# A change to a kernel

A Trainium2 kernel in raw Bass. Each change is traced through the code before it is run; then its result is given, and at the end why.

## The inputs

From the reference program:

~~~python
D_MODEL = 1024
BATCH = 1
SEQ = 256
DEPTH = 1
DEC_BATCH = 8
DEC_SEQ = 16
PAST_LEN = 256
CHUNK = 64
META = 16
HEAD_DIM = 64
MIX_WIDTH = D_MODEL
FOX_WIDTH = MIX_WIDTH // 2
FOX_HEADS = FOX_WIDTH // HEAD_DIM
DIFF_WIDTH = MIX_WIDTH - FOX_WIDTH
DIFF_HEADS = DIFF_WIDTH // (2 * HEAD_DIM)
N_IN = 3 * FOX_WIDTH + FOX_HEADS + 3 * DIFF_WIDTH
SPLITS = [int(i) for i in np.cumsum([FOX_WIDTH, FOX_WIDTH, FOX_WIDTH, FOX_HEADS, DIFF_WIDTH, DIFF_WIDTH, DIFF_WIDTH])[:-1]]
ROPE_THETA = 10000.0
Q_BLOCK = 128
N_EXPERTS = 32
TOP_K = 4
D_FF = D_MODEL
SWIGLU_LIMIT = 7.0
SWIGLU_ALPHA = 1.702
MOE_BLOCK = 128
RMS_EPS = 1e-6
FORGET_BIAS_INIT = 3.0
GAIN_NOISE = 0.01
LAMBDA_STD = 0.1
ROUTER_BIAS_STD = 0.01
BIAS_STD = 0.01
kernel_name = 'fox_diff_hybrid_stream_step'
F32 = jnp.float32
_drawn_inputs = setup_inputs
def setup_inputs(seed: int = 0) -> dict:
    key = jax.random.key(seed)
    ks = iter(jax.random.split(key, 32))
    def normal(shape, scale=1.0):
        return scale * jax.random.normal(next(ks), shape, F32)
    def gain(shape):
        return 1.0 + GAIN_NOISE * normal(shape)
    return {
        'x_prompt': normal((BATCH, SEQ, D_MODEL)),
        'x_sample': normal((DEC_BATCH, DEC_SEQ, D_MODEL)),
        'cache_fox_k': normal((DEPTH, DEC_BATCH, PAST_LEN, FOX_HEADS, HEAD_DIM)),
        'cache_fox_v': normal((DEPTH, DEC_BATCH, PAST_LEN, FOX_HEADS, HEAD_DIM)),
        'cache_fox_logf': jax.nn.log_sigmoid(FORGET_BIAS_INIT + normal((DEPTH, DEC_BATCH, PAST_LEN, FOX_HEADS))),
        'cache_diff_k': normal((DEPTH, DEC_BATCH, PAST_LEN, DIFF_HEADS, 2 * HEAD_DIM)),
        'cache_diff_v': normal((DEPTH, DEC_BATCH, PAST_LEN, DIFF_HEADS, 2 * HEAD_DIM)),
        'meta_tokens': normal((META, D_MODEL)),
        'attn_norm': gain((DEPTH, D_MODEL)),
        'w_in': normal((DEPTH, D_MODEL, N_IN), D_MODEL ** -0.5),
        'b_forget': FORGET_BIAS_INIT + normal((DEPTH, FOX_HEADS), 0.1),
        'fox_q_norm': gain((DEPTH, HEAD_DIM)),
        'fox_k_norm': gain((DEPTH, HEAD_DIM)),
        'diff_q_norm': gain((DEPTH, HEAD_DIM)),
        'diff_k_norm': gain((DEPTH, HEAD_DIM)),
        'lambda_q1': normal((DEPTH, HEAD_DIM), LAMBDA_STD),
        'lambda_k1': normal((DEPTH, HEAD_DIM), LAMBDA_STD),
        'lambda_q2': normal((DEPTH, HEAD_DIM), LAMBDA_STD),
        'lambda_k2': normal((DEPTH, HEAD_DIM), LAMBDA_STD),
        'diff_out_norm': gain((DEPTH, 2 * HEAD_DIM)),
        'w_out': normal((DEPTH, MIX_WIDTH, D_MODEL), MIX_WIDTH ** -0.5),
        'ffn_norm': gain((DEPTH, D_MODEL)),
        'w_router': normal((DEPTH, D_MODEL, N_EXPERTS), D_MODEL ** -0.5),
        'b_router': normal((DEPTH, N_EXPERTS), ROUTER_BIAS_STD),
        'w_gate_up': normal((DEPTH, N_EXPERTS, D_MODEL, 2 * D_FF), D_MODEL ** -0.5),
        'b_gate_up': normal((DEPTH, N_EXPERTS, 2 * D_FF), BIAS_STD),
        'w_down': normal((DEPTH, N_EXPERTS, D_FF, D_MODEL), D_FF ** -0.5),
        'b_down': normal((DEPTH, N_EXPERTS, D_MODEL), BIAS_STD),
    }
def setup_inputs(seed=0):
    import zlib
    import numpy as np
    out = dict(_drawn_inputs(seed))
    spreads = {}
    factors = {'fox_q_norm': 8.0,
     'fox_k_norm': 5.135,
     'diff_k_norm': 3.351,
     'b_gate_up': 8.0,
     'b_down': 8.0}
    for name, (base, spread) in spreads.items():
        noise = np.random.default_rng([zlib.crc32(name.encode()), seed]).standard_normal(out[name].shape)
        drawn = base * np.exp(spread * noise) if base else spread * noise
        out[name] = __import__('jax').numpy.asarray(drawn.astype(out[name].dtype))
    for name, factor in factors.items():
        out[name] = (out[name] * factor).astype(out[name].dtype)
    return out
~~~

## The kernel

This version passes the check below. Parts that the changes do not touch are left out, as marked.

~~~python
import concourse.bass as bass
from concourse import mybir
from contextlib import ExitStack
F32 = mybir.dt.float32
I32 = mybir.dt.int32
U32 = mybir.dt.uint32
ACT = mybir.ActivationFunctionType
ALU = mybir.AluOpType
AX = mybir.AxisListType
D = 1024
META, SEQ, BATCH_D, NEW, PAST = 16, 256, 8, 16, 256
HD = 64
FOX_H, DIFF_H = 8, 4
W = 512
E, TOPK, FF = 32, 4, 1024
P = 128
KC = D // P
EPS = 1e-6
LAM_INIT = 0.8 - 0.6
NEG = -1.0e30
TILES = [(0, META), (META, P), (META + P, P), (META + 2 * P, P)]
NTOK = META + SEQ + P
NKEY_P = META + SEQ
NKEY_S = META + PAST + NEW
SLOTS = 64
PAIRS = E // 2
CHUNKS_OVER = 3 * P // SLOTS - 1
PIECES = 12
RING = 8
SLOT_W = 2048
# ... lines 31 to 37 stand in the diff
    c = {}
# ... lines 39 to 44 stand in the diff
    before = ((i[:, None] < i[None, :]) * 1.0).astype(np.float32)
    c["ones"] = np.ones((P, P))
    c["iota"] = np.tile(np.arange(64.0), (P, 1))
    h, m, q = i // 32, (i // 16) % 2, i % 16
    c["own"] = ((32 * h + q)[:, None] == i[None, :]) * 1.0
    c["maps"] = np.stack([m == 0, m == 1], 1) * 1.0
    c["cumul"] = -1.0 * (i[:, None] <= np.arange(130)[None, :])
    s = np.zeros((P, NKEY_S))
# ... lines 53 to 69 left out
def build(nc, io, out):
    ctx = ExitStack()
    with ctx:
        arena_t = ctx.enter_context(nc.sbuf_tensor("arena", [P, 53200], F32))
        arena = arena_t[:, :]
        psum = ctx.enter_context(nc.psum_tensor("psum", [P, 8 * 512], F32))
        banks = [psum[:, 512 * i:512 * (i + 1)] for i in range(8)]
        def sem(name):
            return ctx.enter_context(nc.semaphore(name))
        def at(off, n):
            return arena[:, off:off + n]
        def at3(off, a, b):
            return at(off, a * b).rearrange("p (a b) -> p a b", a=a)
        def slot(s, n=1):
            return at(s * SLOT_W, n * SLOT_W)
# ... lines 85 to 87 left out
        C = {}
# ... lines 89 to 92 left out
        consts_all = at(base, cur - base)
        bs = at(base + sum(n for k, n in CONSTS[:[k for k, _ in CONSTS].index("cumul")]), 128)
        def take(n):
            nonlocal cur
            cur += n
            return cur - n
        gcol = at(take(20), 20)
        gcol_x = at(take(8), 8)
        lf0 = cur
# ... lines 102 to 113 stand in the diff
        oT = at3(hn0, 8, 3 * P)
        o_rows = at(hn0 + 8 * 3 * P, P)
        a0 = cur
        qT = [at3(a0, 4, SEQ), at3(a0 + 1024, 4, SEQ)]
        kT = [at3(a0 + 2048, 4, NTOK), at3(a0 + 3648, 4, NTOK)]
        qS = [at(a0 + 5248 + 1024 * g, 1024).rearrange("p (j b c) -> p j b c", j=4, b=8) for g in range(2)]
        V = at(a0 + 7296, 2048).rearrange("p (t g n) -> p t g n", t=2, g=2)
        v3 = [at(a0 + 9344 + 1024 * i, 1024).rearrange("p (g n) -> p g n", g=2) for i in range(2)]
# ... lines 122 to 127 left out
        t0 = a0 + 11392
# ... lines 129 to 131 left out
        zo = [at(t0 + 2048 - 512 * i, 512) for i in range(2)]
        rb = at(t0 + 2560, 512)
        gains = at3(t0 + 3072, 4, HD)
        lamv = at3(t0 + 3328, 4, HD)
        rot = at(t0 + 3584, 256).rearrange("p (t c h) -> p t c h", t=4, c=2)
        ss8 = at3(t0 + 3840, 2, 8)
        vecs = at(a0 + 2048, 128)
# ... lines 139 to 145 stand in the diff
        XT = [at3(a0 + 6144 + 1024 * i, 8, P) for i in range(2)]
        w_rt = at3(a0 + 7168, 8, E)
        XTr = [XT[0], at3(a0 + 8192, 8, P), XT[0]]
        tg, tl, sg, ta = [[at(a0 + 8192 + 512 * j + 256 * i, 256) for i in range(2)] for j in range(4)]
        act = at(a0 + 10240, FF)
        act_rows = act.rearrange("s (q p) -> s p q", q=8)
        actT = at3(a0 + 11264, 8, P)
# ... lines 153 to 161 left out
        M = at3(lf0 + 192, 3, E)
# ... lines 163 to 168 left out
        before = at(hn0 + 2800, P)
        ovf = at(hn0 + 2928, 80)
        ovo = at(hn0 + 3008, 80)
        ovm = at(hn0 + 3088, 16)
# ... lines 173 to 178 stand in the diff
            ("actT_done", "actT_a", "actT_v", "down_done", "rows_a", "rows_v")]
        s_x = [sem(f"s_x{t}") for t in range(4)]
        s_win = [sem(f"s_win{b}") for b in range(6)]
        s_wout = sem("s_wout")
        ring_in = [sem(f"ring_in{i}") for i in range(RING)]
        s_ck, s_cv = [sem("s_ck0"), sem("s_ck1")], [sem("s_cv0"), sem("s_cv1")]
        s_v3 = [sem("s_v3_0"), sem("s_v3_1")]
        s_lfc, s_lfn, s_lfout = sem("s_lfc"), sem("s_lfn"), sem("s_lfout")
        s_store = [sem("s_store0"), sem("s_store1")]
        s_vout = sem("s_vout")
        s_xr, s_wrt, s_bdn, s_bgu = sem("s_xr"), sem("s_wrt"), sem("s_bdn"), sem("s_bgu")
        s_bef, bs_ready = sem("s_bef"), sem("bs_ready")
        gates_ready, selg_ready, h_rc = sem("gates_ready"), sem("selg_ready"), sem("h_rc")
        cum_done, ncs_ready, lfT_done = sem("cum_done"), sem("ncs_ready"), sem("lfT_done")
        s_yout = sem("s_yout")
        v_step, a_step, g_step = sem("v_step"), sem("a_step"), sem("g_step")
        sq_done, ms_done, rt_done, xn_done = sem("sq_done"), sem("ms_done"), sem("rt_done"), sem("xn_done")
        vec_T, gcol_done, xT_done, hnT_a, hnT_v = sem("vec_T"), sem("gcol_done"), sem("xT_done"), sem("hnT_a"), sem("hnT_v")
        z_done, z_sq, z_ms, z_rt, z_read, z_out, z_copied = [sem(n) for n in
            ("z_done", "z_sq", "z_ms", "z_rt", "z_read", "z_out", "z_copied")]
        z_scaled, z_T, zT_copied, ff_done = sem("z_scaled"), sem("z_T"), sem("zT_copied"), sem("ff_done")
        gain_ready, zero_ready, meta_v = sem("gain_ready"), sem("zero_ready"), sem("meta_v")
        lg_v, lg_a, lf_ready, lam_v, lam_a, comb_ready = [sem(n) for n in
            ("lg_v", "lg_a", "lf_ready", "lam_v", "lam_a", "comb_ready")]
        kc_T, kc_v, kc_a, kc_g = sem("kc_T"), sem("kc_v"), sem("kc_a"), sem("kc_g")
        scored, maxed, exped, normed, turned, turn_copied, mixed, mix_copied = [sem(n) for n in
            ("scored", "maxed", "exped", "normed", "turned", "turn_copied", "mixed", "mix_copied")]
        o_sq, o_ms, o_rt = sem("o_sq"), sem("o_ms"), sem("o_rt")
        o_done, y_added, h_sq, h_ms, h_rt, h_n = [sem(n) for n in ("o_done", "y_added", "h_sq", "h_ms", "h_rt", "h_n")]
        h_T, hT_a, hT_v, logit_done, top_done, gate_done, route_done = [sem(n) for n in
            ("h_T", "hT_a", "hT_v", "logit_done", "top_done", "gate_done", "route_done")]
        rank_done, table_done = sem("rank_done"), sem("table_done")
        sel_ready, selT_done, selT_copied, xg_done, xg_a, xg_v, piece_done = [sem(n) for n in
            ("sel_ready", "selT_done", "selT_copied", "xg_done", "xg_a", "xg_v", "piece_done")]
        glu_ready, sig_ready, act_ready, scat_done = [sem(n) for n in
            ("glu_ready", "sig_ready", "act_ready", "scat_done")]
        e_step, p_step = sem("e_step"), sem("p_step")
        BLOCKS = [(512, "k", 0), (1024, "v", 0), (2056, "k", 1), (0, "q", 0), (1544, "q", 1), (2568, "v", 1)]
# ... lines 217 to 224 left out
        def rows_of(u):
            bi, _, _, t = units[u]
# ... lines 227 to 290 left out
        def over_blocks(eng, body):
# ... lines 292 to 300 left out
                        eng.nop()
                eng.nop()
# ... lines 303 to 331 stand in the diff
                             ).then_inc(s_lfc, 16)
            def load_cache(b, kv):
                i = b % 2
                for g, name in enumerate(("cache_fox_", "cache_diff_")):
                    sp.dma_start(cache[i][:, 2 * g + "kv".index(kv)],
                                 io[name + kv][0, b].rearrange("(t p) h d -> p t (h d)", p=P)
# ... lines 338 to 344 left out
            for u, (bi, kind, g, t) in enumerate(units):
                r0, n = TILES[t]
                name = ("fox_", "diff_")[g] + kind
                if kind != "q":
                    dst = (out[name + "_p"][0, 0, r0:r0 + n].rearrange("r h d -> r (h d)") if t < 3 else
                           out[name + "_s"][0].rearrange("b i h d -> (b i) (h d)"))
                if kind == "k":
                    sp.wait_ge(z_out, upto(is_n, u + 1))
                    sp.dma_start(dst, zo[upto(is_o, u) % 2][rows_of(u)]).then_inc(s_store[upto(is_o, u) % 2], 16)
                elif kind == "v":
                    sp.wait_ge(z_copied, u + 1 - upto(is_n, u + 1))
# ... lines 356 to 367 stand in the diff
                    sp.dma_start(out["fox_logf_s"][0].rearrange("b i h -> (b i) h"), lf[:, 3]).then_inc(s_lfout, 16)
                    sp.wait_ge(s_lfout, 64)
                    sp.dma_start(lf_new[META:META + NEW], out["fox_logf_s"][0].rearrange("b i h -> i b h")).then_inc(s_lfn, 16)
                for bi in [b for b in range(6) if last_of(b) == u + 1]:
                    sp.wait_ge(z_done, u + 1)
                    if bi < 2:
                        for s in (2 * bi, 2 * bi + 1):
# ... lines 375 to 377 left out
                    elif bi < 5:
                        sp.dma_start(piece_slot(bi), piece_src(0, bi - LEAD)).then_inc(ring_in[bi], 16)
# ... lines 380 to 382 left out
            sp.wait_ge(meta_v, 4)
# ... lines 384 to 396 left out
            for t in range(2):
                sp.dma_start(y[:, t], io["x_prompt"][0, P * t:P * (t + 1), :]).then_inc(s_xr, 16)
            sp.dma_start(y[:, 2], io["x_sample"].rearrange("b i n -> (b i) n")).then_inc(s_xr, 16)
            sp.wait_ge(mixed, NA)
            sp.dma_start(w_rt, io["w_router"][0].rearrange("(k p) e -> p k e", p=P)).then_inc(s_wrt, 16)
# ... lines 402 to 426 left out
            for hf in range(2):
                cols = slice(512 * hf, 512 * hf + 512)
                sp.wait_ge(y_added, y_main + 5 + hf)
                sp.dma_start(out["y_sample"].rearrange("b i n -> (b i) n")[:, cols], y[:, 2, cols]).then_inc(s_yout, 16)
# ... lines 431 to 445 left out
        def _(g_):
            steps = [0]
            def link(ins):
# ... lines 449 to 454 stand in the diff
            for u, (bi, kind, g, t) in enumerate(units):
                if kind == "v" or g == 0:
                    continue
                n = TILES[t][1]
                o = upto(is_o, u)
                rw = rows_of(u)
                zv = zg[rw].rearrange("p (h c d) -> p h c d", h=8, c=2)
# ... lines 462 to 471 left out
                nc.gpsimd.tensor_tensor(ov[:, :, 1], ov[:, :, 1], bv[:, :, 1], ALU.add).then_inc(z_out, 1)
# ... lines 473 to 505 left out
            def build_sel(u, pair, at_, r=None):
# ... lines 507 to 516 left out
                for t in range(3):
                    for x in range(2):
                        cols = slice(SLOTS * x, SLOTS * (x + 1))
                        last = nc.gpsimd.tensor_scalar(sel[u][:, t, cols], C["iota"], pRK[u][:, t, x:x + 1], None, ALU.is_equal)
# ... lines 521 to 525 left out
                for t in range(3):
                    for x in range(2):
                        cols = slice(SLOTS * x, SLOTS * (x + 1))
                        last = nc.gpsimd.tensor_scalar(selg[u][:, t, cols], C["iota"], pRK[u][:, t, x:x + 1],
                                                       pG[u][:, t, x:x + 1], ALU.is_equal, ALU.mult)
# ... lines 531 to 544 left out
        def _(ac):
            steps = [0]
            def link(ins):
# ... lines 548 to 576 stand in the diff
                m = upto(is_n, u)
                bank = banks[2 + m % 2][:, :].rearrange("p (j r) -> p j r", j=4)
                ac.wait_ge(z_T, m + 1)
                if kind == "k":
                    nc.scalar.activation(kT[g][:, :, r0:r0 + n], bank[:, :, 0:n], ACT.Copy).then_inc(zT_copied, 1)
                elif t < 3:
                    nc.scalar.activation(qT[g][:, :, P * (t - 1):P * t], bank, ACT.Copy).then_inc(zT_copied, 1)
# ... lines 584 to 591 left out
            for u, (bi, kind, g, t) in enumerate(units):
                n = TILES[t][1]
                rw = rows_of(u)
                z = z_bank(u)[rw, :]
                m = upto(is_n, u)
                ac.wait_ge(z_done, u + 1)
                if kind != "v":
# ... lines 599 to 605 stand in the diff
                    late.append(u)
                else:
                    if t in (1, 2):
                        dst = V[:, t - 1, g]
                    else:
# ... lines 611 to 622 stand in the diff
                ac.wait_ge(kc_T, 2 * s + 2)
                if s == 1:
                    for i in range(2):
# ... lines 626 to 628 left out
                nc.scalar.activation(kTc[s % 2][:, :, P:2 * P],
                                     banks[5][:, :].rearrange("p (j r) -> p j r", j=4), ACT.Copy).then_inc(kc_a, 1)
            def exps(i):
# ... lines 632 to 636 left out
                if x["where"] == "p":
                    for a in range(2):
                        last = nc.scalar.activation(probs2[i % 3][:, a, 0:x["nk"]], S_pair(i)[:, a, 0:x["nk"]], ACT.Exp,
                                                    bias=stat[:, 12 + c + a:13 + c + a],
                                                    accum_out=stat[:, 18 + c + a:19 + c + a])
# ... lines 642 to 645 left out
            def turn_evac(i):
# ... lines 647 to 658 left out
                if x["where"] == "p":
                    src, dst = banks[4][:, 0:384], pT2[i % 2][:, 0]
                else:
                    src, dst = banks[2 + i % 2][:, 0:384], pT[i % 2].rearrange("p j r -> p (j r)")
                nc.scalar.activation(dst[:, 0:P * nf], src[:, 0:P * nf], ACT.Copy)
                nc.scalar.activation(dst[0:nr, 2 * P:3 * P], src[0:nr, 2 * P:3 * P], ACT.Copy).then_inc(turn_copied, 1)
            def square_rows(i):
# ... lines 666 to 671 left out
                nc.scalar.activation(osq, banks[6 + i % 2][:, 0:P], ACT.Square,
                                     accum_out=stat[:, n % 2:n % 2 + 1]).then_inc(o_sq, 1)
# ... lines 674 to 724 left out
            def gathered(at_, u):
                ac.wait_ge(xg_done, at_(2, 1))
                for k in range(4):
                    last = nc.scalar.activation(XT[u][:, k], banks[6][:, P * k:P * (k + 1)], ACT.Copy,
                                                scale=gcol_x[:, k:k + 1])
                last.then_inc(xg_a, 1)
            def pair(at_, u, next_at=None):
                for n in range(4):
                    ac.wait_ge(glu_ready, at_(4, n + 1))
                    nc.scalar.activation(sg[n % 2], tg[n % 2], ACT.Sigmoid, scale=1.702).then_inc(sig_ready, 1)
# ... lines 735 to 737 left out
                nc.scalar.activation(actT[:, 0:4], banks[4].rearrange("p (c s) -> p c s", c=4), ACT.Copy).then_inc(actT_a, 1)
                ac.wait_ge(selT_done, at_(1, 1))
                nc.scalar.activation(gT, banks[3][:, 0:384], ACT.Copy).then_inc(selT_copied, 1)
                ac.wait_ge(down_done, at_(1, 1))
                nc.scalar.activation(rows[:, 0:512], banks[0], ACT.Copy).then_inc(rows_a, 1)
            ac.wait_ge(s_gx, 16)
# ... lines 744 to 752 left out
        def _(ve):
            steps = [0]
            def link(ins):
                steps[0] += 1
                ins.then_inc(v_step, 1)
# ... lines 758 to 806 stand in the diff
                n = TILES[t][1]
                m = upto(is_n, u)
                rw = rows_of(u)
# ... lines 810 to 816 stand in the diff
                                              ss8[rw, 1].unsqueeze(2).to_broadcast([n, 8, HD]), ALU.mult)
                ins.then_inc(z_read, 1)
                ve.wait_ge(z_read, m + 1)
# ... lines 820 to 822 left out
                if g == 0:
                    o = upto(is_o, u)
                    free_zo(ve, u, o)
                    dst = zo[o % 2]
                else:
                    dst = zg
                ins = nc.vector.tensor_tensor(dst[rw].rearrange("p (h d) -> p h d", h=8),
                                              zn[rw].rearrange("p (h d) -> p h d", h=8),
                                              gains[rw, gi:gi + 1].to_broadcast([n, 8, HD]), ALU.mult)
                if g == 0:
                    ins.then_inc(z_out, 1)
                    ve.wait_ge(z_out, m + 1)
                    nc.vector.tensor_copy(stat[:, 9:10], stat[:, 8:9]).then_inc(z_scaled, 1)
                else:
# ... lines 837 to 849 stand in the diff
                    for i in range(2):
                        ve.wait_ge(s_store[i], 16 * stores_on(NU, i))
# ... lines 852 to 855 left out
            def maxes(i):
# ... lines 857 to 859 left out
                if x["where"] == "p":
                    S = S_pair(i)
                    k0 = META + P * x["qt"]
# ... lines 863 to 865 left out
                else:
                    S = banks[i % 2]
                    k0 = META + PAST
                    if x["g"] == 0:
                        link(nc.vector.tensor_tensor(S[:, k0:k0 + NEW], S[:, k0:k0 + NEW], C["smask"], ALU.add))
# ... lines 871 to 873 left out
                nc.vector.tensor_reduce(out_, src, AX.X, ALU.max, negate=True).then_inc(maxed, 1)
            def norms(i):
# ... lines 876 to 878 left out
                if x["where"] == "s":
                    pr = probs[i % 3][:, 0:x["nk"]]
                    link(nc.vector.reciprocal(stat[:, c:c + 1], stat[:, c:c + 1]))
                    nc.vector.tensor_scalar(pr, pr, stat[:, c:c + 1], None, ALU.mult).then_inc(normed, 1)
# ... lines 883 to 982 left out
                link(nc.vector.tensor_scalar(M[:, t], C["iota"][:, 0:E], ix[:, 0:1], None, ALU.is_equal))
                for j in range(1, TOPK):
                    ins = nc.vector.scalar_tensor_tensor(out=M[:, t], in0=C["iota"][:, 0:E], scalar=ix[:, j:j + 1],
                                                         in1=M[:, t], op0=ALU.is_equal, op1=ALU.add)
# ... lines 987 to 996 left out
                nc.vector.tensor_scalar(GT[:, t], C["iota"][:, 0:E], ix[:, 0:1], g4[:, 0:1], ALU.is_equal, ALU.mult)
                for j in range(1, TOPK):
                    ins = nc.vector.tensor_scalar(tmp[j - 1], C["iota"][:, 0:E], ix[:, j:j + 1], g4[:, j:j + 1],
                                                  ALU.is_equal, ALU.mult)
# ... lines 1001 to 1046 left out
            def pair(at_, u, next_at=None):
# ... lines 1048 to 1079 left out
                for n in range(6):
                    t, hf = n // 2, n % 2
                    cols = slice(512 * hf, 512 * hf + 512)
                    ve.wait_ge(scat_done, at_(6, n + 1))
                    nc.vector.tensor_tensor(y[:, t, cols], banks[4 + n % 2], y[:, t, cols], ALU.add).then_inc(y_added, 1)
            ve.wait_ge(s_gx, 16)
# ... lines 1086 to 1090 left out
                ve.wait_ge(s_yout, at_(48, 64 - 48 * PAIRS))
                pair(at_, 0)
            over_blocks(ve, over)
# ... lines 1094 to 1116 stand in the diff
                m = upto(is_n, u)
                pe.wait_ge(z_out, m + 1)
# ... lines 1119 to 1126 left out
            for u, (bi, kind, g, t) in enumerate(units):
                r0, n = TILES[t]
                if u == meta0:
                    pe.wait_ge(s_win[5], 16)
                    for k in range(8):
                        for b, block_ in enumerate(META_BLOCKS):
                            wv = slot(2 * block_, 2).rearrange("p (k n) -> p k n", k=8)
                            last = mm(banks[7][32 * b:32 * b + META, :], hnT[:, k, 0:META], wv[:, k],
                                      start=(k == 0), stop=(k == 7))
                            if k == 7:
                                last.then_inc(z_done, 1)
# ... lines 1138 to 1143 stand in the diff
                        if is_n(units[i]):
                            pe.wait_ge(z_read, upto(is_n, i + 1))
                        else:
# ... lines 1147 to 1165 stand in the diff
            pe.wait_ge(lf_ready, 3)
            pe.wait_ge(comb_ready, 1)
# ... lines 1168 to 1469 left out
    arrays, io, out = {}, {}, {}
    consts, rot, before = constants()
# ... lines 1472 to 1474 left out
        io[name] = nc.dram_tensor(f"in_{name}", a.shape, mybir.dt.from_np(a.dtype), kind="ExternalInput").ap()
# ... lines 1476 to 1480 left out
~~~

## The check

Each version is built for the chip and then run in the instruction-level simulator with its race detector on. The run must end, and the outputs must be finite and agree with the reference within bounds. A version can fail by a data race, a semaphore race, a deadlock, NaN or inf, wrong values, a read of memory that it has not written, or a refusal by the build. The simulator fills memory that was never written with NaN and refuses most reads of bytes that still belong to an earlier tile.

## Change 1, to the kernel above

~~~diff
--- before.py
+++ after.py
@@ -31,7 +31,9 @@
 PIECE_W = 4096
 LEAD = 2
 Y_BASE = 6
-CONSTS = [("ident", 128), ("eye4", 32), ("smask", 16), ("ones", 128), ("iota", 64), ("own", 128), ("maps", 2),
+X_ORDER = (1, 2, 3, 0)
+LOG_UNIT = 4
+CONSTS = [("ident", 128), ("eye4", 32), ("pick", 8), ("smask", 16), ("ones", 128), ("iota", 64), ("own", 128), ("maps", 2),
           ("cumul", 130), ("cumul_s", 288), ("offs", 8), ("causal", 128), ("chunk", 128)]
 def constants():
     import numpy as np
@@ -39,6 +41,7 @@
     i = np.arange(P)
     c["ident"] = np.eye(P)
     c["eye4"] = np.tile(np.eye(E), (4, 1))
+    c["pick"] = np.tile(np.eye(E)[:, 0:8], (4, 1))
     c["causal"] = np.where(i[None, :] > i[:, None], NEG, 0.0)
     c["chunk"] = np.where(i[None, :] // 64 > i[:, None] // 64, NEG, 0.0)
     c["smask"] = np.where(np.arange(NEW)[None, :] > (i % NEW)[:, None], NEG, 0.0)
@@ -102,12 +105,12 @@
         lf_cache = at(take(128), 128).rearrange("p (t b h) -> p t b h", t=2, b=8)
         lf_new = at3(take(64), 8, 8)
         lf = at3(take(32), 4, 8)
-        w_ff = at3(take(64), 8, 8)
-        nb_ff = at(take(2), 2)
+        take(66)
         ncs = at(lf0, NKEY_S)
         comb = C["own"]
         b_rt = at(take(32), 32)
         stat = at(take(48), 48)
+        xeps = stat[:, 36:40]
         nc0 = take(NKEY_P)
         hnT = at3(take(8 * NTOK), 8, NTOK)
         hn0 = cur - 8 * NTOK
@@ -139,7 +142,11 @@
         junk = at(t0, 1024)
         xs = [at(14 * SLOT_W + 1024 * t, 1024) for t in range(4)]
         cache = [at((12 + 2 * i) * SLOT_W, 4096).rearrange("p (s t n) -> p s t n", s=4, t=2) for i in range(2)]
-        ffv, ffl, nc_p = at(t0 + 2560, NTOK), at(t0 + 1024, NTOK), at(nc0, NKEY_P)
+        nc_p = at(nc0, NKEY_P)
+        w_ff = at3(a0 + 9344, 8, 32)
+        ffc = at(a0 + 9600, NTOK)
+        ffv, ffl = at3(a0 + 10000, 4, 8), at3(a0 + 10032, 4, 8)
+        b_ff = at(a0 + 10064, 8)
         osq = C["cumul_s"][:, 0:P]
         y = at3(a0, 3, D)
         x2n = at3(a0 + 3072, 3, D)
@@ -173,6 +180,9 @@
         junk2 = act
         ident = C["ident"]
         s_const, s_rot, s_small, s_wff = sem("s_const"), sem("s_rot"), sem("s_small"), sem("s_wff")
+        s_ident, s_win0b, s_bff, wff_zero = sem("s_ident"), sem("s_win0b"), sem("s_bff"), sem("wff_zero")
+        ff_copied, ffn_done, ncp_done, x_scale = sem("ff_copied"), sem("ffn_done"), sem("ncp_done"), sem("x_scale")
+        s_gains = sem("s_gains")
         s_gx = sem("s_gx")
         s_vec, o_turned, o_copied, h_done = sem("s_vec"), sem("o_turned"), sem("o_copied"), sem("h_done")
         actT_done, actT_a, actT_v, down_done, rows_a, rows_v = [sem(n) for n in
@@ -303,29 +313,37 @@
             eng.nop()
         @block.sync
         def _(sp):
-            sp.dma_start(xs[0][0:META], io["meta_tokens"][:, :]).then_inc(s_x[0], 16)
+            sp.dma_start(ident, io["consts"][:, 0:P]).then_inc(s_ident, 16)
             for t in range(2):
                 sp.dma_start(xs[1 + t], io["x_prompt"][0, P * t:P * (t + 1), :]).then_inc(s_x[1 + t], 16)
             sp.dma_start(xs[3], io["x_sample"].rearrange("b i n -> (b i) n")).then_inc(s_x[3], 16)
-            sp.dma_start(consts_all, io["consts"][:, :]).then_inc(s_const, 16)
-            for i, (name, n) in enumerate((("attn_norm", 8), ("ffn_norm", 8), ("diff_out_norm", 1))):
-                sp.dma_start(vecs[8 * i:8 * i + n], io[name][0].rearrange("(k p) -> k p", p=P)).then_inc(s_vec, 16)
-            sp.dma_start(gcol_x, io["ffn_norm"][0].rearrange("(p k) -> p k", p=P)).then_inc(s_gx, 16)
             def load_w_in(bi):
                 c0 = BLOCKS[bi][0]
                 sp.dma_start(slot(2 * bi, 2).rearrange("p (k n) -> p k n", k=8),
                              io["w_in"][0, :, c0:c0 + W].rearrange("(k p) n -> p k n", p=P)).then_inc(s_win[bi], 16)
+            def load_first(k0, arrived):
+                c0 = BLOCKS[0][0]
+                sp.dma_start(slot(k0 // 4).rearrange("p (k n) -> p k n", k=4),
+                             io["w_in"][0, P * k0:P * (k0 + 4), c0:c0 + W].rearrange("(k p) n -> p k n", p=P)
+                             ).then_inc(arrived, 16)
+            load_first(0, s_win[0])
+            load_first(4, s_win0b)
+            for j in range(8):
+                sp.dma_start(xs[0][META * j:META * (j + 1)], io["meta_tokens"][:, :]).then_inc(s_x[0], 16)
+            load_w_in(1)
+            sp.dma_start(consts_all[:, P:], io["consts"][:, P:]).then_inc(s_const, 16)
             with nc.allow_non_contiguous_dma(reason="eight columns of w_in"):
-                sp.dma_start(nb_ff[0:8, 0:1], io["b_forget"][0].rearrange("(h o) -> h o", o=1)).then_inc(s_wff, 16)
-                sp.dma_start(w_ff, io["w_in"][0, :, 1536:1544].rearrange("(k p) n -> p k n", p=P)).then_inc(s_wff, 16)
-            load_w_in(0)
-            for i, name in enumerate(("fox_q_norm", "fox_k_norm", "diff_q_norm", "diff_k_norm")):
-                sp.dma_start(gains[:, i], io[name][0].partition_broadcast(P)).then_inc(s_small, 16)
+                sp.wait_ge(wff_zero, 1)
+                sp.dma_start(w_ff[:, :, 0:8], io["w_in"][0, :, 1536:1544].rearrange("(k p) n -> p k n", p=P)
+                             ).then_inc(s_wff, 16)
+            sp.dma_start(b_ff, io["b_forget"][0].partition_broadcast(P)).then_inc(s_bff, 16)
             for i, name in enumerate(("lambda_q1", "lambda_k1", "lambda_q2", "lambda_k2")):
                 sp.dma_start(lamv[:, i], io[name][0].partition_broadcast(P)).then_inc(s_small, 16)
             sp.dma_start(rot.rearrange("p t c h -> p (t c h)"), io["rot"][:, :]).then_inc(s_rot, 16)
+            load_w_in(2)
+            sp.dma_start(gcol_x, io["ffn_norm"][0].rearrange("(p k) -> p k", p=P)).then_inc(s_gx, 16)
             sp.dma_start(b_rt, io["b_router"][0].partition_broadcast(P)).then_inc(s_small, 16)
-            for bi in range(1, 6):
+            for bi in range(3, 6):
                 load_w_in(bi)
             for t in range(2):
                 sp.dma_start(lf_cache[:, t], io["cache_fox_logf"][0, :, P * t:P * (t + 1)].rearrange("b p h -> p b h")
@@ -356,12 +374,13 @@
                     src = V[:, t - 1, g] if t in (1, 2) else zo[upto(is_o, u) % 2][rows_of(u)]
                     which = s_vout if t in (1, 2) else s_store[upto(is_o, u) % 2]
                     sp.dma_start(dst, src).then_inc(which, 16)
-                if u == 0:
+                if u == 2:
                     sp.wait_ge(xT_done, 4)
+                    sp.wait_ge(sq_done, 2)
                     load_cache(1, "k")
                     load_cache(1, "v")
                 if u == 6:
-                    sp.wait_ge(lf_ready, 2)
+                    sp.wait_ge(lf_ready, 1)
                     for t_ in range(3):
                         r0, n = TILES[t_]
                         sp.dma_start(out["fox_logf_p"][0, 0, r0:r0 + n], lf[0:n, t_]).then_inc(s_lfout, 16)
@@ -449,6 +468,7 @@
                 steps[0] += 1
                 ins.then_inc(g_step, 1)
                 g_.wait_ge(g_step, steps[0])
+            nc.gpsimd.memset(w_ff.rearrange("p k n -> p (k n)"), 0.0).then_inc(wff_zero, 1)
             for g in range(2):
                 nc.gpsimd.memset(at(a0 + 5248 + 1024 * g, 1024), 0.0).then_inc(zero_ready, 1)
             g_.wait_ge(s_rot, 16)
@@ -548,29 +568,44 @@
                 steps[0] += 1
                 ins.then_inc(a_step, 1)
                 ac.wait_ge(a_step, steps[0])
+            for i, (name, n) in enumerate((("attn_norm", 8), ("ffn_norm", 8), ("diff_out_norm", 1))):
+                ac.dma_start(vecs[8 * i:8 * i + n], io[name][0].rearrange("(k p) -> k p", p=P)).then_inc(s_vec, 16)
+            for i, name in enumerate(("fox_q_norm", "fox_k_norm", "diff_q_norm", "diff_k_norm")):
+                ac.dma_start(gains[:, i], io[name][0].partition_broadcast(P)).then_inc(s_gains, 16)
             ac.wait_ge(gain_ready, 1)
-            for t in range(4):
-                n = TILES[t][1]
-                ac.wait_ge(s_x[t], 16)
-                link(nc.scalar.activation(junk[0:n], xs[t][0:n], ACT.Square, accum_out=stat[0:n, t:t + 1]))
-            nc.scalar.activation(stat[:, 8:9], stat[:, 8:9], ACT.Square).then_inc(sq_done, 1)
-            ac.wait_ge(ms_done, 1)
-            nc.scalar.activation(stat[:, 4:8], stat[:, 0:4], ACT.Sqrt).then_inc(rt_done, 1)
             ac.wait_ge(vec_T, 1)
             nc.scalar.activation(gcol[:, 0:17], banks[0][:, 480:497], ACT.Copy).then_inc(gcol_done, 1)
             ac.wait_ge(gcol_done, 1)
-            for t in range(4):
+            def hn_evac(t):
                 r0, n = TILES[t]
-                ac.wait_ge(xT_done, t + 1)
+                ac.wait_ge(xT_done, X_ORDER.index(t) + 1)
                 for k in range(4):
                     last = nc.scalar.activation(hnT[:, k, r0:r0 + n], banks[2 * t][:, P * k:P * k + n], ACT.Copy,
                                                 scale=gcol[:, k:k + 1])
                 last.then_inc(hnT_a, 1)
-            for f, i in ((ACT.Exp, 1), (ACT.Ln, 2)):
-                ac.wait_ge(lg_v, i)
-                nc.scalar.activation(ffl[0:8], ffl[0:8], f).then_inc(lg_a, 1)
-            ac.wait_ge(lam_v, 1)
-            nc.scalar.activation(stat[:, 10:12], stat[:, 10:12], ACT.Exp).then_inc(lam_a, 1)
+            def x_squares(t):
+                ac.wait_ge(s_x[t], 16 if t else 128)
+                return nc.scalar.activation(junk if t else xs[0], xs[t], ACT.Square, accum_out=stat[:, t:t + 1])
+            for t in (1, 2, 3):
+                hn_evac(t)
+            for t in (1, 2, 3):
+                link(x_squares(t))
+            nc.scalar.activation(stat[:, 8:9], stat[:, 8:9], ACT.Square).then_inc(sq_done, 1)
+            ac.wait_ge(ms_done, 1)
+            nc.scalar.activation(stat[:, 5:8], stat[:, 1:4], ACT.Sqrt).then_inc(rt_done, 1)
+            def meta_rows():
+                hn_evac(0)
+                link(x_squares(0))
+                nc.scalar.activation(stat[:, 45:46], stat[:, 45:46], ACT.Square).then_inc(sq_done, 1)
+                ac.wait_ge(ms_done, 2)
+                nc.scalar.activation(stat[:, 4:5], stat[:, 0:1], ACT.Sqrt).then_inc(rt_done, 1)
+            def log_gates():
+                for f, i in ((ACT.Exp, 1), (ACT.Ln, 2)):
+                    ac.wait_ge(lg_v, i)
+                    nc.scalar.activation(ffl, ffl, f).then_inc(lg_a, 1)
+                    if i == 1:
+                        ac.wait_ge(lam_v, 1)
+                        nc.scalar.activation(stat[:, 10:12], stat[:, 10:12], ACT.Exp).then_inc(lam_a, 1)
             def zT_evac(u):
                 bi, kind, g, t = units[u]
                 r0, n = TILES[t]
@@ -599,7 +634,7 @@
                     if m >= 1:
                         ac.wait_ge(z_ms, m)
                     if m == 0:
-                        ac.wait_ge(hnT_v, 4)
+                        ac.wait_ge(x_scale, 1)
                     nc.scalar.activation(sq[rw], z, ACT.Square).then_inc(z_sq, 1)
                     ac.wait_ge(z_ms, m + 1)
                     nc.scalar.activation(ss8[rw, 1], ss8[rw, 0], ACT.Sqrt).then_inc(z_rt, 1)
@@ -611,12 +646,16 @@
                         o = upto(is_o, u)
                         free_zo(ac, u, o)
                         dst = zo[o % 2][rw]
-                    nc.scalar.activation(dst, z, ACT.Copy).then_inc(z_copied, 1)
+                    nc.scalar.activation(dst, z, ACT.Copy, scale=stat[rw, t:t + 1]).then_inc(z_copied, 1)
                     if t == 0:
                         for i in range(2):
-                            nc.scalar.activation(v3[i][0:META, g], z, ACT.Copy).then_inc(meta_v, 1)
+                            nc.scalar.activation(v3[i][0:META, g], z, ACT.Copy, scale=stat[rw, t:t + 1]).then_inc(meta_v, 1)
                 while late and late[0] <= u - 2:
                     zT_evac(late.pop(0))
+                if u == 1:
+                    meta_rows()
+                if u == LOG_UNIT:
+                    log_gates()
             while late:
                 zT_evac(late.pop(0))
             def kc_evac(s):
@@ -758,49 +797,70 @@
                 ve.wait_ge(v_step, steps[0])
             link(nc.vector.memset(stat, 1.0))
             nc.vector.tensor_copy(stat[:, 9:10], stat[:, 8:9]).then_inc(gain_ready, 1)
-            ve.wait_ge(sq_done, 1)
-            nc.vector.tensor_scalar(stat[:, 0:4], stat[:, 0:4], 1.0 / D, EPS, ALU.mult, ALU.add).then_inc(ms_done, 1)
-            ve.wait_ge(rt_done, 1)
-            link(nc.vector.reciprocal(stat[:, 0:4], stat[:, 4:8]))
-            for t in range(4):
-                n = TILES[t][1]
-                nc.vector.tensor_scalar(xs[t][0:n], xs[t][0:n], stat[0:n, t:t + 1], None, ALU.mult).then_inc(xn_done, 1)
             ve.wait_ge(gcol_done, 1)
-            for t in range(4):
+            def hn_evac(t):
                 r0, n = TILES[t]
-                ve.wait_ge(xT_done, t + 1)
+                ve.wait_ge(xT_done, X_ORDER.index(t) + 1)
                 for k in range(4):
                     last = nc.vector.tensor_scalar(hnT[:, 4 + k, r0:r0 + n], banks[2 * t + 1][:, P * k:P * k + n],
                                                    gcol[:, 4 + k:5 + k], None, ALU.mult)
                 last.then_inc(hnT_v, 1)
-            ve.wait_ge(s_small, 16 * 9)
+            def x_scales(n_, c):
+                cols = slice(c[0], c[-1] + 1)
+                ve.wait_ge(sq_done, n_)
+                nc.vector.tensor_scalar(stat[:, cols], stat[:, cols], 1.0 / D, EPS, ALU.mult, ALU.add).then_inc(ms_done, 1)
+                ve.wait_ge(ms_done, n_)
+                link(nc.vector.tensor_scalar(xeps[:, cols], stat[:, cols], EPS, None, ALU.mult))
+                ve.wait_ge(rt_done, n_)
+                link(nc.vector.reciprocal(stat[:, cols], stat[:, 4 + c[0]:5 + c[-1]]))
+                nc.vector.tensor_copy(stat[:, 9:10], stat[:, 8:9]).then_inc(x_scale, 1)
+            for t in (1, 2, 3):
+                hn_evac(t)
+            x_scales(1, (1, 2, 3))
+            ve.wait_ge(s_gains, 16 * 4)
             for i in (0, 2):
                 link(nc.vector.tensor_scalar(gains[:, i], gains[:, i], HD ** -0.5, None, ALU.mult))
-            ve.wait_ge(ff_done, 1)
-            v, a = ffv[0:8], ffl[0:8]
-            link(nc.vector.tensor_scalar(v, banks[6][0:8, 0:NTOK], nb_ff[0:8, 0:1], None, ALU.add))
-            link(nc.vector.tensor_scalar(a, v, -1.0, None, ALU.mult))
-            nc.vector.tensor_tensor(a, a, v, ALU.min).then_inc(lg_v, 1)
-            ve.wait_ge(lg_a, 1)
-            nc.vector.tensor_scalar(a, a, 1.0, None, ALU.add).then_inc(lg_v, 1)
-            ve.wait_ge(lg_a, 2)
-            link(nc.vector.tensor_scalar(v, v, 0.0, None, ALU.min))
-            link(nc.vector.tensor_tensor(a, a, v, ALU.subtract))
-            nc.vector.tensor_tensor_scan(nc_p[0:8], a[:, 0:NKEY_P], a[:, 0:NKEY_P], 0.0, ALU.add, ALU.bypass
-                                         ).then_inc(lf_ready, 1)
-            ve.wait_ge(lf_ready, 1)
-            link(nc.vector.tensor_copy(nc_p[32:40], nc_p[0:8]))
-            for i in range(2):
-                link(nc.vector.tensor_tensor(lamv[:, 2 * i], lamv[:, 2 * i], lamv[:, 2 * i + 1], ALU.mult))
-                link(nc.vector.tensor_reduce(stat[:, 10 + i:11 + i], lamv[:, 2 * i], AX.X, ALU.add))
-            nc.vector.tensor_copy(stat[:, 9:10], stat[:, 8:9]).then_inc(lam_v, 1)
-            ve.wait_ge(lam_a, 1)
-            link(nc.vector.tensor_tensor(stat[:, 11:12], stat[:, 11:12], stat[:, 10:11], ALU.subtract))
-            link(nc.vector.tensor_scalar(stat[:, 11:12], stat[:, 11:12], -LAM_INIT, None, ALU.add))
-            link(nc.vector.tensor_scalar(gcol[:, 16:17], gcol[:, 16:17], 1.0 - LAM_INIT, None, ALU.mult))
-            link(nc.vector.scalar_tensor_tensor(out=C["maps"][:, 0:1], in0=C["maps"][:, 1:2], scalar=stat[:, 11:12],
-                                                in1=C["maps"][:, 0:1], op0=ALU.mult, op1=ALU.add))
-            nc.vector.tensor_scalar(comb, comb, C["maps"][:, 0:1], None, ALU.mult).then_inc(comb_ready, 1)
+            def lambdas():
+                ve.wait_ge(s_small, 16 * 5)
+                for i in range(2):
+                    link(nc.vector.tensor_tensor(lamv[:, 2 * i], lamv[:, 2 * i], lamv[:, 2 * i + 1], ALU.mult))
+                    link(nc.vector.tensor_reduce(stat[:, 10 + i:11 + i], lamv[:, 2 * i], AX.X, ALU.add))
+                nc.vector.tensor_copy(stat[:, 9:10], stat[:, 8:9]).then_inc(lam_v, 1)
+            def lambda_maps():
+                ve.wait_ge(lam_a, 1)
+                link(nc.vector.tensor_tensor(stat[:, 11:12], stat[:, 11:12], stat[:, 10:11], ALU.subtract))
+                link(nc.vector.tensor_scalar(stat[:, 11:12], stat[:, 11:12], -LAM_INIT, None, ALU.add))
+                link(nc.vector.tensor_scalar(gcol[:, 16:17], gcol[:, 16:17], 1.0 - LAM_INIT, None, ALU.mult))
+                ve.wait_ge(s_const, 16)
+                link(nc.vector.scalar_tensor_tensor(out=C["maps"][:, 0:1], in0=C["maps"][:, 1:2], scalar=stat[:, 11:12],
+                                                    in1=C["maps"][:, 0:1], op0=ALU.mult, op1=ALU.add))
+                nc.vector.tensor_scalar(comb, comb, C["maps"][:, 0:1], None, ALU.mult).then_inc(comb_ready, 1)
+            def gate_logits():
+                ve.wait_ge(ff_done, 1)
+                link(nc.vector.memset(ffv, 0.0))
+                nc.vector.tensor_copy(ffc, banks[6][:, 0:NTOK]).then_inc(ff_copied, 1)
+                ve.wait_ge(ffn_done, 1)
+                ve.wait_ge(s_bff, 16)
+                for t_ in range(4):
+                    n_ = TILES[t_][1]
+                    ins = nc.vector.scalar_tensor_tensor(out=ffv[0:n_, t_], in0=banks[6][0:n_, 448 + 8 * t_:456 + 8 * t_],
+                                                         scalar=stat[0:n_, t_:t_ + 1], in1=b_ff[0:n_],
+                                                         op0=ALU.mult, op1=ALU.add)
+                link(ins)
+                link(nc.vector.tensor_scalar(ffl, ffv, -1.0, None, ALU.mult))
+                nc.vector.tensor_tensor(ffl, ffl, ffv, ALU.min).then_inc(lg_v, 1)
+            def gate_logs():
+                ve.wait_ge(lg_a, 1)
+                nc.vector.tensor_scalar(ffl, ffl, 1.0, None, ALU.add).then_inc(lg_v, 1)
+                ve.wait_ge(lg_a, 2)
+                link(nc.vector.tensor_scalar(ffv, ffv, 0.0, None, ALU.min))
+                nc.vector.tensor_tensor(lf, ffv, ffl, ALU.subtract).then_inc(lf_ready, 1)
+                ve.wait_ge(lf_ready, 1)
+                nc.vector.tensor_copy(lf_new[0:META], lf[0:META, 0:1].to_broadcast([META, 8, 8])).then_inc(lf_ready, 1)
+            def gate_sums():
+                ve.wait_ge(ncp_done, 1)
+                link(nc.vector.tensor_copy(nc_p[0:8], banks[6][0:8, 0:NKEY_P]))
+                nc.vector.tensor_copy(nc_p[32:40], nc_p[0:8]).then_inc(lf_ready, 1)
             for u, (bi, kind, g, t) in enumerate(units):
                 if kind == "v":
                     continue
@@ -810,7 +870,8 @@
                 z = z_bank(u)[rw, :].rearrange("p (h d) -> p h d", h=8)
                 ve.wait_ge(z_sq, m + 1)
                 link(nc.vector.tensor_reduce(ss8[rw, 0], sq[rw].rearrange("p (h d) -> p h d", h=8), AX.X, ALU.add))
-                nc.vector.tensor_scalar(ss8[rw, 0], ss8[rw, 0], 1.0 / HD, EPS, ALU.mult, ALU.add).then_inc(z_ms, 1)
+                nc.vector.tensor_scalar(ss8[rw, 0], ss8[rw, 0], 1.0 / HD, xeps[rw, t:t + 1], ALU.mult, ALU.add
+                                        ).then_inc(z_ms, 1)
                 ve.wait_ge(z_rt, m + 1)
                 link(nc.vector.reciprocal(ss8[rw, 1], ss8[rw, 1]))
                 ins = nc.vector.tensor_tensor(zn[rw].rearrange("p (h d) -> p h d", h=8), z,
@@ -837,13 +898,15 @@
                     ins.then_inc(z_scaled, 1)
                     ve.wait_ge(z_scaled, m + 1)
                 if m == 1:
-                    ve.wait_ge(lfT_done, 1)
-                    for t_ in range(4):
-                        b = TILES[t_][1]
-                        ins = nc.vector.tensor_scalar(lf[0:b, t_], banks[6][0:b, 448 + 8 * t_:456 + 8 * t_], -1.0, None, ALU.mult)
-                    ins.then_inc(lf_ready, 1)
-                    ve.wait_ge(lf_ready, 2)
-                    nc.vector.tensor_copy(lf_new[0:META], lf[0:META, 0:1].to_broadcast([META, 8, 8])).then_inc(lf_ready, 1)
+                    hn_evac(0)
+                    x_scales(2, (0,))
+                if m == 2:
+                    lambdas()
+                    gate_logits()
+                    gate_logs()
+                    lambda_maps()
+                if m == 3:
+                    gate_sums()
             def kc_evac(s):
                 ve.wait_ge(kc_T, 2 * s + 1)
                 if s == 1:
@@ -1094,23 +1157,44 @@
         @block.tensor
         def _(pe):
             mm = nc.tensor.matmul
-            pe.wait_ge(s_const, 16)
+            pe.wait_ge(s_ident, 16)
             pe.wait_ge(s_vec, 48)
             nc.tensor.transpose(banks[0][:, 480:497], vecs[0:17], ident[0:17, 0:17]).then_inc(vec_T, 1)
-            pe.wait_ge(gcol_done, 1)
-            for t in range(4):
+            def turn_x(t):
                 n = TILES[t][1]
-                pe.wait_ge(xn_done, t + 1)
+                pe.wait_ge(s_x[t], 16 if t else 128)
                 for k in range(8):
                     last = nc.tensor.transpose(banks[2 * t + k // 4][:, P * (k % 4):P * (k % 4) + n],
                                                xs[t][0:n, P * k:P * (k + 1)], ident[0:n, 0:n])
                 last.then_inc(xT_done, 1)
-            pe.wait_ge(hnT_a, 4)
-            pe.wait_ge(hnT_v, 4)
-            pe.wait_ge(s_wff, 32)
-            for k in range(8):
-                last = mm(banks[6][0:8, 0:NTOK], w_ff[:, k], hnT[:, k], start=(k == 0), stop=(k == 7))
-            last.then_inc(ff_done, 1)
+            for t in (1, 2, 3):
+                turn_x(t)
+            def gate_products():
+                pe.wait_ge(hnT_a, 4)
+                pe.wait_ge(hnT_v, 4)
+                pe.wait_ge(s_wff, 16)
+                for k in range(8):
+                    j = k % 4
+                    last = mm(banks[6][32 * j:32 * j + 32, 0:NTOK], w_ff[:, k], hnT[:, k], start=(k < 4), stop=(k >= 4))
+                last.then_inc(ff_done, 1)
+            def gate_rows():
+                pe.wait_ge(ff_copied, 1)
+                pe.wait_ge(s_const, 16)
+                for t_ in range(4):
+                    r0, n = TILES[t_]
+                    last = mm(banks[6][0:n, 448 + 8 * t_:456 + 8 * t_], ffc[:, r0:r0 + n], C["pick"], start=True, stop=True)
+                last.then_inc(ffn_done, 1)
+            def gate_cumulate():
+                pe.wait_ge(lf_ready, 1)
+                R, later = banks[6][0:8], C["cumul"][:, P:P + 1]
+                mm(R[:, 0:META], lf[0:META, 0], C["cumul"][0:META, 0:META], start=True, stop=False, skip_group_check=True)
+                mm(R[:, META:NKEY_P], lf[0:META, 0], later[0:META].to_broadcast([META, SEQ]), start=True, stop=False,
+                   skip_group_check=True)
+                mm(R[:, META:META + P], lf[:, 1], C["cumul"][:, 0:P], start=False, stop=False, skip_group_check=True)
+                mm(R[:, META + P:NKEY_P], lf[:, 1], later.to_broadcast([P, P]), start=False, stop=False,
+                   skip_group_check=True)
+                mm(R[:, META + P:NKEY_P], lf[:, 2], C["cumul"][:, 0:P], start=False, stop=True,
+                   skip_group_check=True).then_inc(ncp_done, 1)
             def turn_z(u):
                 bi, kind, g, t = units[u]
                 n = TILES[t][1]
@@ -1138,6 +1222,12 @@
                 elif t != 0:
                     if t == 1:
                         pe.wait_ge(s_win[bi], 16)
+                    if u < 3:
+                        pe.wait_ge(hnT_a, u + 1)
+                        pe.wait_ge(hnT_v, u + 1)
+                    if u in (0, 1):
+                        pe.wait_ge(hnT_a, 2)
+                        pe.wait_ge(hnT_v, 2)
                     wide = wide_before(u)
                     if len(wide) >= 2:
                         i = wide[-2]
@@ -1147,19 +1237,23 @@
                             pe.wait_ge(z_copied, i + 1 - upto(is_n, i + 1))
                     wv = slot(2 * bi, 2).rearrange("p (k n) -> p k n", k=8)
                     for k in range(8):
+                        if u == 0 and k == 4:
+                            pe.wait_ge(s_win0b, 16)
                         last = mm(z_bank(u), hnT[:, k, r0:r0 + n], wv[:, k], start=(k == 0), stop=(k == 7))
                     last.then_inc(z_done, 1)
                 if kind != "v":
                     late.append(u)
-                if u == 1:
-                    pe.wait_ge(lf_ready, 1)
-                    for t_ in range(4):
-                        a, b = TILES[t_]
-                        last = nc.tensor.transpose(banks[6][0:b, 448 + 8 * t_:456 + 8 * t_], ffl[0:8, a:a + b], ident[0:8, 0:8])
-                    last.then_inc(lfT_done, 1)
                 newest = u - 1 if u < meta0 else -1 if u < meta0 + 4 else meta0 if u < NU - 1 else u
                 while late and late[0] <= newest:
                     turn_z(late.pop(0))
+                if u == 1:
+                    turn_x(0)
+                if u == 2:
+                    gate_products()
+                if u == 3:
+                    gate_rows()
+                if u == 6:
+                    gate_cumulate()
             while late:
                 turn_z(late.pop(0))
             pe.wait_ge(zT_copied, upto(is_n, NU))
~~~

### Trace

**Step 1. Hunks in order.**
- CONSTS gains `pick` (8 columns); `X_ORDER` and `LOG_UNIT` are new.
- Allocation: `take(66)` replaces `w_ff`/`nb_ff`. `xeps` is stat 36:40. `w_ff`, `ffc`, `ffv`, `ffl`, `b_ff` move to a0+9344..10072.
- Nine new semaphores.
- SP: ident is loaded alone, meta tokens eight times, block 0 in halves. `vecs` and `gains` go to the ACT queue. Cache 1 loads at u==2; the lf store waits `lf_ready` 1.
- Pool zeroes `w_ff`.
- ACT: raw x is evacuated, squares come afterwards, `meta_rows` follows u=1 and `log_gates` follows u=4. V copies are scaled by stat.
- DVE: `x_scales`, `xeps` in the norm, gate and lambda work after m=1, 2, 3.
- PE: `turn_x(0)` after u=1, gate products/rows/cumulate after u=2, 3, 6.

**Step 2. Space and constants.** The constants now sum to 1188. If base is 16*2048 = 32768 (its line is left out): 33956, +28 = 33984 (lf0), +290 = 34274, +80 = 34354, +272 = 34626, +3200 = 37826 = a0. The highest visible buffer, `ss8`, ends at a0+11392+3856 = 53074 words, or 212296 bytes, against 53200 words (212800 bytes). It fits. `ncs` needs 288 words from lf0 and 290 are held.

**Step 3. New places in v3[0].** `w_ff` takes 9344..9600, `ffc` ends at 10000, `ffv` at 10032, `ffl` at 10064, `b_ff` at 10072. V ends at 9344, so they do not meet. Could a meta write to `v3[0]` come too soon? ACT writes it after a meta unit's `z_done`, and PE issues that after `gate_cumulate` waited `lf_ready` 1, by which time DVE and ACT are finished with these buffers. This takes meta0 > 6, which agrees with the wait on `s_win[5]`. The `w_ff` DMA waits `wff_zero`.

**Step 4. Raw x and the banks.** Tiles 1, 2, 3 use banks 2..7. PE no longer waits `gcol_done`; bank 0 is next written by `turn_x(0)`. ACT reads bank 0 columns 480:497 before its first `hnT_a`, and PE has waited `hnT_a` 2 for u=0. That read is ordered. Do z banks collide with tile 0 in banks 0 and 1? `z_bank` is left out. The explicit wait for two evacuations before u=0 fits banks 4/5, which tile 2 held; turned z uses 2/3 and meta uses 7. Nothing printed puts a z unit in bank 0 or 1. `turn_z(0)` writes bank 2, and tile 1 has been evacuated by then.

**Step 5. xs lifetime.** `s_x[0]` gets 8*16 = 128, the value waited for. ACT squares xs[0] in place only after `hn_evac(0)` waited `xT_done` 4, so PE's reads are over. Tiles 1..3 write `junk`, with `link` between them. SP overwrites xs with cache 1 after `xT_done` 4 and `sq_done` 2, which cover every reader. `sq` may share `junk`'s space; the same engine waited its squares through `link`.

**Step 6. Scale arithmetic.** Let s = mean(x²)+eps. Raw z needs division by sqrt(mean(z²)+eps*s). `xeps` is stat*EPS, taken before the reciprocal and linked. DVE and ACT both only read stat 1:4 until `rt_done`; the reciprocal reads 5:8 and writes 1:4. The second round reads 4:5 and writes 0. Meta units sit on partitions 32b..32b+15, where xs[0] repeats the sixteen tokens, so stat column 0 is right there. V copies carry the scale. Is stat 0 ordered for ACT's meta V copies? ACT's m=3 waits `z_ms` 4, after DVE's second `x_scales`.

**Step 7. First columns and counts.** `load_first(0)` fills slot 0 with k=0..3, and `load_first(4)` fills slot 1. PE waits `s_win[0]` at t==1 and `s_win0b` at k==4. `s_small` now has 4+1 DMAs and `16 * 5` is waited; `s_gains` has 4. Ident covers column 0..127 and the rest waits `s_const`: PE in `gate_rows`, DVE before `maps`. A left-out waiter on `s_small` cannot be seen; the old total of 9 was fully accounted for.

**Step 8. Gate products.** k=0..3 start quadrants 0..3, k=4..7 add to them. The Trainium skill's PSUM page says a first matmul clears bits per bank and quadrant, so the four sums stay apart. `w_ff` columns 8..31 are zero, hence finite. `pick` sums the four 32-row groups. `gate_rows` writes 448:480 after `ff_copied`, and DVE reads after `ffn_done`, so no two engines touch bank 6 together.

**Step 9. Gate values.** ffv = sum*scale+b, with rows outside tile 0 zeroed by the memset. ffl = -|v|, then exp, +1, ln; lf = min(v,0)-ffl, which is log-sigmoid. `lg_v` 1, 2 and `lg_a` 1, 2 match. `lf_ready` reaches 1 at lf, 2 at lf_new, 3 at nc_p; SP reads lf at 1 and PE needs 3.

**Step 10. Cumulation.** Columns 0:16 get the meta prefix; 16:272 start with the meta total. Does the second start ruin the first? It clears bits but not data (same skill page), and 0:16 is never added to again. The later three matmuls add onto set bits: 16:144 gets tile 1's prefix, 144:272 its total plus tile 2's prefix. `cumul` is negative, giving -cumsum(logf), the old sign. `later` is column 128, all -1. DVE reads after `ncp_done`.

**Step 11. Deadlock run.** Taking units as t=1,2,3 per block, m=0,1,2 are u=0,1,2 and m=3 is u=6.
- u=1: PE does `turn_z(0)`, then `turn_x(0)`; ACT and DVE have finished m=1's exchange and wait `xT_done` 4. Met.
- m=2 on DVE: `z_out` is issued before the hooks, so PE's `turn_z(2)` at u=3 proceeds. `ff_done` comes after u=2 and `ffn_done` after u=3.
- `lg_a` 1 needs ACT past u=4: PE's u=4 needs `z_read` 3, already given. `lam_v` was raised before `gate_logits`. Met.
- u=6: PE's own matmul precedes `gate_cumulate`; `lf_ready` 1 needs only ACT's u=4 work. DVE's `gate_sums` then gets `ncp_done`.
- SP at u==2 needs `sq_done` 2, from `meta_rows`. Met.

No cycle appears.

**Step 12. Operands.** ACT may issue DMAs. `xeps` as second scalar and stat as Copy scale are [P,1] operands on matching partitions. `scalar_tensor_tensor` has one PSUM tensor input. stat 45 and 36:40 keep their values as far as printed lines show.

**Step 13. Weighing.** No fault follows from the printed lines. The riskiest new access is `turn_x(0)` writing banks 0 and 1 in the middle of the projection. The ACT read of `gcol` is closed by `pe.wait_ge(hnT_a, 2)`; the unseen `z_bank` is the remaining doubt, with unseen uses of stat 36:40. The forecast is a pass.

Verdict before the run: it passes the check (chance of passing: 82 in 100).

### Result

The version passed the check. It also gave the right result on a Trainium2 chip.

## Why change 1 passed

A near version failed with a data race:

~~~text
RaceCondition: Single-core race (core 0)
WRITE(arena) without proper synchronization with prior op WRITE(arena) which is Activation instruction #34, but this WRITE is only synchronized with Activation instructions through #29.
Prior Instruction I-1177 : ACT Activation wait:S[s_x0]>=128 out=[dt.float32@arena_set+49218:[[53200, 128], [1, 1024]], dt.float32@arena_set+34306:[[53200, 128], [1, 1]]] in=[dt.float32@arena_set+28672:[[53200, 128], [1, 1024]], 0, 1, 0] func=ActivationFunctionType.Square  update:S[a_step]++1
[cut]
~~~

From that version to this one:

~~~diff
--- before.py
+++ after.py
@@ -586,5 +586,5 @@
             def x_squares(t):
                 ac.wait_ge(s_x[t], 16 if t else 128)
-                return nc.scalar.activation(junk, xs[t], ACT.Square, accum_out=stat[:, t:t + 1])
+                return nc.scalar.activation(junk if t else xs[0], xs[t], ACT.Square, accum_out=stat[:, t:t + 1])
             for t in (1, 2, 3):
                 hn_evac(t)
@@ -597,5 +597,5 @@
                 hn_evac(0)
                 link(x_squares(0))
-                nc.scalar.activation(stat[:, 8:9], stat[:, 8:9], ACT.Square).then_inc(sq_done, 1)
+                nc.scalar.activation(stat[:, 45:46], stat[:, 45:46], ACT.Square).then_inc(sq_done, 1)
                 ac.wait_ge(ms_done, 2)
                 nc.scalar.activation(stat[:, 4:5], stat[:, 0:1], ACT.Sqrt).then_inc(rt_done, 1)
~~~

The easiest place to break is `meta_rows()`, which ACT runs after unit 1 while the other engines are already normalising units. In the near version, tile 0's Square wrote `junk`. In the message this is the output at arena+49218, 1024 wide, which equals t0 = 37826+11392. A later write was ordered only through Activation #29, while the Square is #34. The message does not name the later writer. It is likely a scratch write of the unit path, such as DVE's `zn`; the lines that place `sq`, `zn` and `zg` are left out.

Tiles 1 to 3 may use `junk`, because their linked squares come before `sq_done` 1, which DVE waits for before any unit. Tile 0 has no such order, so `junk if t else xs[0]` makes it square in place. `hn_evac(0)` has waited `xT_done` 4, so PE has finished reading xs[0], and SP reloads that space only after `sq_done` 2.

The second changed line moves the marker square to `stat[:, 45:46]`. At `stat[:, 8:9]` it would write what DVE copies for `z_scaled`, with nothing printed ordering the two. That pair is likely a second race; no printed run reports it. The rule that unordered accesses of two engines to the same bytes fail, where at least one is a write, comes from the check and the message.

The trace in hindsight. The forecast was right. Step 5 decided it, by finding that tile 0 is squared in place behind `xT_done` 4 and reloaded behind `sq_done` 2. It did not say why tile 0 may not use `junk` as tiles 1 to 3 do, and step 12 passed `stat` column 45 without naming DVE's reads of column 8. Step 13 put the main risk in banks 0 and 1 instead. Steps 2, 3, 4 and 11 rested on left-out lines: the base offset, the value of meta0, `z_bank` and the unit order. The message's addresses 49218 and 34306 confirm step 2's base and a0. The pass settles for the simulator that `z_bank` and unseen uses of `stat` 36:40 do no harm there; the chip run gave the right result.

To carry over. When a start-up step is moved into a running loop, check each scratch output and each dummy marker operand it writes against what the other engines now use at that moment, even where the result is thrown away.
